# A change to a kernel

A Trainium2 kernel in raw Bass. Each change is traced through the code before it is run; then its result is given, and at the end why.

## The inputs

From the reference program:

~~~python
D_MODEL = 1024
BATCH = 1
SEQ = 256
DEPTH = 2
CHUNK = 64
HEAD_DIM = 64
N_HEADS_ATTN = 8
N_IDX_HEADS = 4
IDX_DIM = 64
TOPK_MAX = 256
Q_BLOCK = 64
N_HEADS_RET = 4
N_HEADS_MLSTM = 4
CONV_WIDTH = 4
ROPE_THETA = 10000.0
N_EXPERTS = 16
N_GROUPS = 4
EXPERTS_PER_GROUP = N_EXPERTS // N_GROUPS
TOP_K_EXPERTS = 2
D_FF_EXPERT = 256
LN_EPS = 1e-5
MIX_ATTN = N_HEADS_ATTN * HEAD_DIM
MIX_RET = N_HEADS_RET * HEAD_DIM
MIX_MLSTM = N_HEADS_MLSTM * HEAD_DIM
D_MIX = MIX_ATTN + MIX_RET + MIX_MLSTM
DEEPNORM_ALPHA = (2.0 * DEPTH) ** 0.25
DEEPNORM_BETA = (8.0 * DEPTH) ** -0.25
SPLIT_SIZES = (
    MIX_ATTN, MIX_ATTN, MIX_ATTN,
    N_IDX_HEADS * IDX_DIM, IDX_DIM, N_IDX_HEADS,
    MIX_RET, MIX_RET, MIX_RET, MIX_RET,
    MIX_MLSTM, MIX_MLSTM, MIX_MLSTM, MIX_MLSTM,
    N_HEADS_MLSTM, N_HEADS_MLSTM,
)
IN_PROJ_WIDTH = sum(SPLIT_SIZES)
SPLIT_OFFSETS = tuple(int(v) for v in np.cumsum((0,) + SPLIT_SIZES)[:-1])
SPLIT_POINTS = SPLIT_OFFSETS[1:]
BLOCK = 128
def setup_inputs(seed=0):
    out = dict(first_inputs(seed))
    for name, value in second_inputs(seed + 1).items():
        if name != "x":
            out[name + "_2"] = value
    return out
def setup_inputs(seed=0):
    import zlib
    import numpy as np
    out = dict(_drawn_inputs(seed))
    spreads = {}
    factors = {'i_bias': 64.0,
     'conv_b': 4.193,
     'lam_k1_2': 5.04,
     'lam_q2_2': 3.417,
     'lam_k2_2': 3.135,
     'gmlp_ln_b_2': 5.255,
     'swa_sinks_2': 4.212,
     'g_ple_gate_2': 4.403}
    for name, (base, spread) in spreads.items():
        noise = np.random.default_rng([zlib.crc32(name.encode()), seed]).standard_normal(out[name].shape)
        drawn = base * np.exp(spread * noise) if base else spread * noise
        out[name] = __import__('jax').numpy.asarray(drawn.astype(out[name].dtype))
    for name, factor in factors.items():
        out[name] = (out[name] * factor).astype(out[name].dtype)
    return out
~~~

## The kernel

This version passes the check below. Parts that the changes do not touch are left out, as marked.

~~~python
from contextlib import ExitStack
import concourse.bass as bass
from concourse import mybir
import numpy as np
F32 = mybir.dt.float32
F32R = mybir.dt.float32r
I32 = mybir.dt.int32
U32 = mybir.dt.uint32
ALU = mybir.AluOpType
ACT = mybir.ActivationFunctionType
AX = mybir.AxisListType
P = 128
D = 1024
SEQ = 256
TT = SEQ // P
KT = D // P
# ... lines 17 to 37 left out
NE = 16
NG = 4
EG = NE // NG
FE = 256
# ... lines 42 to 55 left out
DENSE = 2
BLOCKS = [(2, 3)] + [tuple(range(b * EG, b * EG + EG)) for b in range(1, NG + 1)]
NB = len(BLOCKS)
NU = BLOCKS[-1][-1] + 1
SLOTS = NB * P
def block_of(n):
    return n // EG
def next_features(n):
    return 1 if n == BLOCKS[0][0] else block_of(n) + 1 if 0 < block_of(n) < NB - 1 and n % EG == 1 else None
# ... lines 65 to 76 left out
EARLY_K = 1
# ... lines 78 to 92 left out
def ring_order():
    order = []
    for l, s in enumerate(FIRST):
        names = {0: "ada0 ada1 ada2 ada3 idx aq ada4 ak ada5 av ada6 mqk ada7 mvo rqk ada8 ada9 rvg wo0 wo1",
                 1: "idx aq ada4 ak ada5 av ada6 mqk ada7 mvo rqk ada8 ada9 rvg wo0 wo1"}[l].split()
        for n in range(NU):
            names.append(f"gu{n}")
# ... lines 100 to 102 left out
    for s in SECOND:
        order += [(s, n) for n in ["avcv", "aq", "ak", "buv", "cqk", "wo0", "wo1"]]
        order += [(s, f"gu{e}") for e in range(NF)] + [(s, "pg0"), (s, "pg1")]
# ... lines 106 to 111 left out
def first_down_order():
    return [(s, f"dn{n}") for s in FIRST for n in range(DENSE, NU)]
def transfers(stage, name):
    if name.startswith("gu") or name == "idx" or (stage[0] == "b" and name == "avcv"):
        return 2
    return 7 if stage[0] == "b" and name == "cqk" else 1
B_ADA, LN_MIX_G, LN_MIX_B, LN_FFN_G, LN_FFN_B = 0, 96, 112, 128, 144
G_MIX, G_FFN, G_PLE, B_SP, CONV_W, CONV_B = 160, 176, 192, 208, 216, 248
# ... lines 120 to 126 stand in the diff
C1 = {"decay": 0, "causal": NR * 384, "vis": NR * 384 + 256}
C1_W = NR * 384 + 256 + TT * SEQ
C2 = {"dist": 0, "wdist": TT * SEQ}
C2_W = 2 * TT * SEQ
def constants():
    p = np.arange(P)[:, None]
    j = np.arange(SEQ)[None, :]
    shared = np.zeros((P, C_SHARED), np.float32)
    shared[:, CONST["ident"]:CONST["ident"] + P] = np.eye(P)
    shared[:, CONST["invf"]:CONST["invf"] + HALF] = np.float32(10000.0) ** (
        -np.arange(HALF, dtype=np.float32) / np.float32(HALF))
    shared[:, CONST["first4"]:CONST["first4"] + NG] = np.arange(NG, 0, -1)
    shared[:, CONST["first16"]:CONST["first16"] + NE] = np.arange(NE, 0, -1)
    shared[:, CONST["before"]:CONST["before"] + P] = p < np.arange(P)[None, :]
# ... lines 141 to 146 stand in the diff
        decay = np.where(j >= p, np.exp(np.maximum(j - p, 0) * log_gamma), 0.0) * HD ** -0.5
        c1[:, h * 384:h * 384 + 256] = decay
        c1[:, h * 384 + 256:h * 384 + 384] = decay[:, :P]
    c1[:, C1["causal"]:C1["causal"] + SEQ] = np.where(j >= p, 0.0, -BIG)
    c2 = np.zeros((P, C2_W), np.float32)
    for t in range(TT):
        q = t * P + p
        c1[:, C1["vis"] + t * SEQ:C1["vis"] + (t + 1) * SEQ] = np.where(j < (q // 64 + 1) * 64, 0.0, -BIG)
        dist = np.abs(q - j)
        c2[:, t * SEQ:(t + 1) * SEQ] = dist
        c2[:, C2["wdist"] + t * SEQ:C2["wdist"] + (t + 1) * SEQ] = np.where(dist <= 128, dist, BIG)
    rows = np.zeros((NR, NR, P), np.float32)
    for h in range(NR):
        rows[h, h, :] = -1.0
    lam = np.array([[0.8 - 0.6 * np.exp(-0.3 * l), 0.2 + 0.6 * np.exp(-0.3 * l)] for l in range(DEPTH)], np.float32)
    return {"c_shared": shared, "c_first": c1, "c_second": c2, "c_rows": rows, "c_lam": lam}
class Done:
# ... lines 164 to 168 left out
    def step(self, name=None, stage=None):
        self.n += 1
        if name is not None:
            self.also(name, stage)
        return 1
# ... lines 174 to 177 left out
    def of(self, stage, name):
        return self.known[stage, name] if self.known else 1
    def at(self, by, name):
        return self.of(by.stage, name)
    def now(self):
        return self.n
class Ring:
    def __init__(self, sems, slots, order):
        self.sems, self.slots, self.order = sems, slots, order
        self.place = {key: c for c, key in enumerate(order)}
        self.count, total = {}, [0] * slots
        for c, (stage, name) in enumerate(order):
            total[c % slots] += 16 * transfers(stage, name)
            self.count[stage, name] = total[c % slots]
    def slot(self, stage, name):
        return self.place[stage, name] % self.slots
    def sem(self, stage, name):
        return self.sems[self.slot(stage, name)]
    def level(self, stage, name):
        return self.count[stage, name]
    def earlier(self, stage, name):
        c = self.place[stage, name] - self.slots
        return self.order[c] if c >= 0 else None
def program(nc, ins, out, known):
    ctx = ExitStack()
    with ctx:
# ... lines 204 to 212 left out
        slots_x = nc.dram_tensor("slots_x", (SLOTS, D), F32).ap()
        slots_y = nc.dram_tensor("slots_y", (SLOTS, D), F32).ap()
        slots_gate = nc.dram_tensor("slots_gate", (SLOTS, EG), F32).ap()
# ... lines 216 to 233 left out
        ex, ex_parts = sb_parts("ex", [P, 3, TT * FE])
        sact = ex[:, 0, :].rearrange("p (t f) -> p t f", t=TT)
        hid = ex[:, 1, :].rearrange("p (t f) -> p t f", t=TT)
        hidT = ex_parts[:, 2, :].rearrange("p (t f n) -> p t f n", t=TT, f=FE // P)
        prm = ex[:, 1, 0:2 * P].rearrange("p (a n) -> p a n", a=2)
        small = sb("small", [P, SMALL])
# ... lines 240 to 262 left out
        psum = ctx.enter_context(nc.psum_tensor("psum", [P, 8, N], F32))
        tensor_done, vector_done, scalar_done = sem("tensor_done"), sem("vector_done"), sem("scalar_done")
# ... lines 265 to 276 left out
        xg_landed, slot_gates_landed = sem("xg_landed"), sem("slot_gates_landed")
# ... lines 278 to 280 left out
        T = Done(tensor_done, known.get("T"))
        V = Done(vector_done, known.get("V"))
        A = Done(scalar_done, known.get("A"))
        S = Done(None, known.get("S"))
# ... lines 285 to 324 left out
        def take(name, reader, bank=None, pair=False):
            if bank is None:
                bank = turn[0] + (turn[0] % 2 if pair else 0)
                bank %= 6
                turn[0] = (bank + (2 if pair else 1)) % 6
            banks = (bank, bank + 1) if pair else (bank,)
            for done, stage, mark in dict.fromkeys(on_bank[b] for b in banks if b in on_bank):
                pe.wait_ge(done.sem, done.of(stage, mark))
            for b in banks:
                on_bank[b] = (reader, T.stage, ("read", name))
            bank_of[T.stage, name] = (bank, pair)
            return psum[:, bank:bank + 2, :] if pair else psum[:, bank, :]
        def bank(E, name):
            b, pair = bank_of[E.stage, name]
            return psum[:, b:b + 2, :] if pair else psum[:, b, :]
# ... lines 340 to 358 left out
        grow = ex.rearrange("p a n -> p (a n)").rearrange("p (r n) -> p r n", r=6)
# ... lines 360 to 374 left out
        own = ex[:, 1, 0:TT * P].rearrange("p (t n) -> p t n", t=TT)
        by_token = ex[:, 0, 0:SEQ]
        restart()
        w_hi = [buf(KT, N, of=arena_parts) for _ in range(2)]
        d_hi = [buf(FE // P, D, of=arena_parts) for _ in range(2)]
        hidT_lo = buf(TT, FE // P, P, of=arena_parts)
        assert used[0] <= tail, (used[0], tail)
        used[0] = free
        dense_hid = buf(DENSE, TT, FE)
        at_d = 2 * KT * N
        f_slots = [dring[:, i] for i in range(DS)] + [arena[:, at_d + i * FE // P * D:at_d + (i + 1) * FE // P * D].rearrange("p (f n) -> p f n", n=D) for i in range(FS - DS)]
        at_T = at_d + (FS - DS) * FE // P * D
# ... lines 387 to 392 stand in the diff
        y2m = arena[:, 2 * KT * N:2 * KT * N + TT * D].rearrange("p (t n) -> p t n", t=TT)
        used[0] = tail
        h_hi = (o_cat_parts[:, :, :].rearrange("p t (k n) -> p t k n", n=P),
                buf(TT, KT, P, of=arena_parts))
        h_hi3 = arena_parts[:, 2 * KT * N:2 * KT * N + TT * D].rearrange("p (t k n) -> p t k n", t=TT, n=P)
# ... lines 398 to 409 left out
        scores, biased, bmask, onehot, sel, gate = (sc(TT * NE) for _ in range(6))
        pairs, gsum, key4, t2 = sc(8 * 6), sc(8), sc(8), sc(TT)
        place, gate4, slot_gates, many, over_group = sc(8), sc(TT * EG), sc(NB * EG), sc(NG), sc(1)
# ... lines 413 to 418 left out
        c8 = ex[0:KT, 0, 0:P]
# ... lines 420 to 430 left out
        def transposed(tag, src, t, at, ready=None):
            lower, upper = take((tag, t, 0), V, at), take((tag, t, 1), A, at + 1)
            for k in (4, 5, 6, 7, 0, 1, 2, 3):
                if ready is not None and k % 4 == 0:
                    pe.wait_ge(vector_done, V.at(T, (*ready, k // 4)))
                last = nc.tensor.transpose((upper if k >= 4 else lower)[:, k % 4 * P:(k % 4 + 1) * P],
# ... lines 437 to 456 left out
        def token_product(ps, t, w, n, ks=range(KT)):
# ... lines 458 to 476 left out
        def transposed_parts(tag, src, t, at, before, mark):
            halves = [take((tag, t, h), V, at + h) for h in range(2)]
            pe.wait_ge(vector_done, V.of(before, mark))
# ... lines 480 to 483 left out
        def upper_product(ps, hi, t, name, w_of, rest, started=True):
# ... lines 485 to 525 left out
        def pe_experts(ne, stage):
            hi = h_hi[stage[0] == "b"]
            def gu(e, t, ks=range(KT)):
                if t:
                    pe.wait_ge(vector_done, V.at(T, ("hid", e - 1, 1)))
# ... lines 531 to 536 left out
                last.then_inc(tensor_done, T.step((f"gu{t}", e)))
            def tr(e, t):
                pe.wait_ge(vector_done, V.at(T, ("hid", e, t)))
# ... lines 540 to 565 left out
        def pe_first(l):
# ... lines 567 to 612 left out
            if l == 0:
                pe.wait_ge(vector_done, V.of("start", "cact"))
# ... lines 615 to 654 left out
                last.then_inc(tensor_done, T.step((name, "T", t)))
# ... lines 656 to 674 left out
            def gates_T():
                pe.wait_ge(vector_done, V.at(T, ("gates", 1)))
# ... lines 677 to 865 left out
            def router():
                ps = take("router", A, 4)
                for k in range(KT):
                    o = ps[:, 0:SEQ].rearrange("p (t n) -> p t n", t=TT)
                    nc.tensor.matmul(o, wr_hi_parts[:, k * NE:k * NE + P], h_hi[0][:, :, k, :], start=k == 0, stop=False)
                    nc.tensor.matmul(ps[:, 0:SEQ], wr_hi_parts[:, k * NE:k * NE + P], h_lo[:, k, :], start=False, stop=False)
                    last = nc.tensor.matmul(o, wr_parts[:, k * NE:k * NE + P], h_hi[0][:, :, k, :], start=False, stop=k == KT - 1)
# ... lines 873 to 890 left out
            for t in range(TT):
                last = nc.tensor.transpose(ps[:, t * NE:(t + 1) * NE], scoresT[:, t * P:(t + 1) * P], ident[0:NE, 0:NE])
            last.then_inc(tensor_done, T.step("scores"))
            first_half_gu(stage, 1, range(4)).then_inc(tensor_done, T.step(("gu", 0)))
            def ranks():
                pe.wait_ge(vector_done, V.at(T, "groups"))
                ps = take("ranks", V, 3)
                before = cshared[:, CONST["before"]:CONST["before"] + P]
                all_of = ones[:, 0:P]
                nc.tensor.matmul(ps[:, 0:NG], before, gsum[:, 0:NG], start=True, stop=True)
                nc.tensor.matmul(ps[:, NG:2 * NG], before, gsum[:, NG:2 * NG], start=True, stop=False)
                nc.tensor.matmul(ps[:, NG:2 * NG], all_of, gsum[:, 0:NG], start=False, stop=True)
                nc.tensor.matmul(ps[:, 2 * NG:3 * NG], all_of, gsum[:, 0:NG], start=True, stop=False)
                nc.tensor.matmul(ps[:, 2 * NG:3 * NG], all_of, gsum[:, NG:2 * NG], start=False, stop=True).then_inc(tensor_done, T.step("ranks"))
# ... lines 905 to 916 stand in the diff
                    if k % 4 == 0:
                        pe.wait_ge(vector_done, V.at(T, ("parts", n, k // 4)))
                    last = split_product(ps, h_hi[0][:, t, k, :], h_lo[:, k, t * P:(t + 1) * P],
                                         w[:, k, :], w_rest[:, k, 0:N], k == 0, k == KT - 1)
                return last
            def unit_gate_up(n):
                b = block_of(n)
                if n == BLOCKS[b][0]:
# ... lines 925 to 927 left out
                pe.wait_ge(vector_done, V.at(T, ("hid", n - 2) if n - 2 >= DENSE else ("up read", 1, n % 2)))
                pe.sem_inc(waited)
                gate_up(psum[:, n % 2, :], n, b % 2).then_inc(tensor_done, T.step(("gu", n)))
# ... lines 931 to 934 left out
            def unit_tr(n):
                pe.wait_ge(vector_done, V.at(T, ("hid", n)))
                hid_transposed(psum[:, 2 + n % 2, :], hid[:, n % 2, :], ("tr", n))
            def dense_tr(e, t):
                pe.wait_ge(vector_done, V.at(T, ("dense hid", e, t)))
                pe.sem_inc(waited)
                before = {(0, 0): ("hidT", NU - 3), (1, 0): ("hidT", NU - 2), (0, 1): ("hidT", NU - 1), (1, 1): ("dense hidT", 1, 0)}[e, t]
                pe.wait_ge(scalar_done, A.at(T, before))
                hid_transposed(psum[:, dense_bank(e, t), :], dense_hid[:, e, t, :], ("dense tr", e, t))
            def down(at, hT_of, w, first, final):
                for f in range(FE // P):
                    for h in range(2):
                        last = nc.tensor.matmul(psum[:, at + h, :], hT_of[:, f, :], w[:, f, h * N:(h + 1) * N],
                                                start=first and f == 0, stop=final and f == FE // P - 1)
                return last
            def unit_down(n):
# ... lines 951 to 955 left out
                down(at, plain_hidT[:, n % 2], f_slots[DF.slot(stage, f"dn{n}")], n == BLOCKS[b][0], n == BLOCKS[b][-1]).then_inc(tensor_done, T.step(("dn", n)))
                if n == BLOCKS[b][-1]:
                    on_bank[at], on_bank[at + 1] = (V, stage, ("out", b, 0)), (A, stage, ("out", b, 1))
            def dense_down(e, t):
# ... lines 960 to 966 left out
                pe.wait_ge(scalar_done, A.at(T, ("dense hidT", e, t)))
                down(4 + 2 * t, dense_hidT(e, t), dense_weights(stage)[:, e], e == 0, False).then_inc(tensor_done, T.step(("dense dn", e, t)))
            def joined(t):
                pe.wait_ge(y_gathered[t], 16 * (l + 1))
                for h in range(2):
                    last = nc.tensor.matmul(psum[:, 4 + 2 * t + h, :], ident, yg[:, t, h * N:(h + 1) * N], start=False, stop=True)
                last.then_inc(tensor_done, T.step(("joined", t)))
            ranks()
# ... lines 975 to 985 stand in the diff
                    slot_features(next_features(n))
                if n > DENSE:
                    unit_down(n - 1)
                unit_sum(n)
# ... lines 990 to 1004 left out
            T.also("dense")
            for t in range(TT):
                on_bank[t] = (V, stage, ("hid", NU - 2 + t))
                on_bank[3 - t] = (A, stage, ("dense hidT", t, 1))
# ... lines 1009 to 1093 left out
                last.then_inc(tensor_done, T.step((tag, "S", s)))
# ... lines 1095 to 1264 left out
        def ts(o, a, s1, s2, op0, op1=None):
            if op1 is None:
                return nc.vector.tensor_scalar(o, a, s1, None, op0)
            return nc.vector.tensor_scalar(o, a, s1, s2, op0, op1)
# ... lines 1269 to 1278 left out
        def ada(stage, name, s, before, early=None):
            first = 0 if early is None else EARLY_K
# ... lines 1281 to 1287 left out
            ts(a, w[:, first, 0:N], cact[:, first:first + 1], None, ALU.mult).then_inc(vector_done, V.step())
# ... lines 1289 to 1301 left out
        def sum_gate(c, ps, name, number):
            dve.wait_ge(tensor_done, T.at(V, ("sum", name)))
            dve.wait_ge(gate_bias_loaded, 16 * number)
# ... lines 1305 to 1327 left out
        def head_variance(name, hn, sq, hs, hv):
            vsum(hs, hn).then_inc(vector_done, V.step())
            dve.wait_ge(vector_done, V.now())
            ts(hs, hs, 1.0 / HD, None, ALU.mult).then_inc(vector_done, V.step())
# ... lines 1332 to 1338 left out
            ts(hv, hv, 1.0 / HD, LN_EPS, ALU.mult, ALU.add).then_inc(vector_done, V.step((name, "var")))
# ... lines 1340 to 1356 left out
        def moments(name, t):
# ... lines 1358 to 1361 left out
            ts(rstd[:, t:t + 1], agg[:, 2 * t + 1:2 * t + 2], LN_EPS, None, ALU.add).then_inc(vector_done, V.step((name, "var", t)))
            dve.wait_ge(vector_done, V.now())
        def normed(name, t):
# ... lines 1365 to 1367 left out
            for c in (1, 0):
                n = slice(c * N, (c + 1) * N)
                ts(x[:, t, n], x[:, t, n], agg[:, 2 * t:2 * t + 1], rstd[:, TT + t:TT + t + 1], ALU.subtract, ALU.mult).then_inc(vector_done, V.step(("xn", name, t, c)))
# ... lines 1371 to 1376 left out
        def modulated(tag, name, t, scale, shift=None):
            dve.wait_ge(tensor_done, T.at(V, (tag, t, 0)))
            ps = bank(V, (tag, t, 0))
            for k in range(4):
                o, a = hT[:, k, t * P:(t + 1) * P], ps[:, k * P:(k + 1) * P]
                if shift is None:
                    ts(o, a, scale[:, k:k + 1], None, ALU.mult).then_inc(vector_done, V.step((name, t, 0, k)))
                else:
                    ts(o, a, scale[:, k:k + 1], shift[:, k:k + 1], ALU.mult, ALU.add).then_inc(vector_done, V.step((name, t, 0, k)))
# ... lines 1386 to 1401 left out
        def chunk_rest(stage, name, q, n=N):
            k = slice(4 * q, 4 * q + 4)
            dve.wait_ge(scalar_done, A.of(stage, ("hi", name, q)))
            tt(g_rest(stage, name)[:, k, 0:n], gslot(stage, name)[:, k, 0:n], rounded(stage, name, q)[:, :, 0:n], ALU.subtract).then_inc(vector_done, V.step(("lo", name, q), stage))
        def weights_rest(e, qs=range(2)):
            w, w_rest, hi = gslot(V.stage, f"gu{e}"), g_rest(V.stage, f"gu{e}"), w_hi[e % 2]
            for q in qs:
                k = slice(q * KT // 2, (q + 1) * KT // 2)
                dve.wait_ge(scalar_done, A.at(V, ("w_hi", e, q)))
                tt(w_rest[:, k, 0:N], w[:, k, 0:N], hi[:, k, :], ALU.subtract).then_inc(vector_done, V.step(("parts", e, q)))
# ... lines 1412 to 1418 left out
        def dve_experts(ne, more):
            def scaled_hid(e, t):
                dve.wait_ge(scalar_done, A.at(V, ("silu", e, t)))
                stt(hid[:, t, :], psum[:, t, FE:2 * FE], scale[:, t:t + 1], sact[:, t, :], ALU.mult, ALU.mult).then_inc(vector_done, V.step(("hid", e, t)))
# ... lines 1423 to 1431 left out
        def parameter_columns():
# ... lines 1433 to 1436 left out
            for c in (8, 32):
                ts(bcol[:, :, c:c + 8], bcol[:, :, c:c + 8], 1.0, None, ALU.add).then_inc(vector_done, V.step())
            dve.wait_ge(vector_done, V.now())
        def rotation(t, cos):
# ... lines 1441 to 1449 left out
            if cos == 0:
                ts(ang, invf, posf[:, t:t + 1], None, ALU.mult).then_inc(vector_done, V.step())
                dve.wait_ge(vector_done, V.now())
            ts(k, ang, 1.0 / TWO_PI, 0.25 * cos, ALU.mult, ALU.add).then_inc(vector_done, V.step())
            dve.wait_ge(vector_done, V.now())
            ts(k, k, ROUND, None, ALU.add).then_inc(vector_done, V.step())
            dve.wait_ge(vector_done, V.now())
            ts(k, k, -ROUND, None, ALU.add).then_inc(vector_done, V.step())
# ... lines 1458 to 1463 left out
            ts(r, r, np.pi / 2 * cos, None, ALU.add).then_inc(vector_done, V.step())
            dve.wait_ge(vector_done, V.now())
            o = (cosf if cos else sinf)[:, t, HALF:HD]
            ts(o, r, -3.141592, 3.141592, ALU.max, ALU.min).then_inc(vector_done, V.step(("angle", t, cos)))
# ... lines 1468 to 1471 left out
        def rotation_tables(t):
            dve.wait_ge(scalar_done, A.at(V, ("trig", t)))
            nc.vector.tensor_copy(cosf[:, t, 0:HALF], cosf[:, t, HALF:HD]).then_inc(vector_done, V.step())
            ts(sinf[:, t, 0:HALF], sinf[:, t, HALF:HD], -1.0, None, ALU.mult).then_inc(vector_done, V.step())
            dve.wait_ge(vector_done, V.now())
        def dve_first(l):
# ... lines 1478 to 1500 left out
            else:
                scale, shift = folded["mix"]
                for t in range(TT):
                    dve.wait_ge(tensor_done, T.of(FIRST[l - 1], ("joined", t)))
# ... lines 1505 to 1513 left out
            slots = {}
            def rope_chunk(name, t, nh):
# ... lines 1516 to 1519 left out
                if i >= 3:
                    dve.wait_ge(tensor_done, T.at(V, (slots[i - 3][0], "T", slots[i - 3][1])))
                o = roped[:, i % 3, :]
                if name == "idx":
                    nc.vector.tensor_copy(iw[:, t * (NI + 2 * NR):(t + 1) * (NI + 2 * NR)], ps[:, IW - IQ:N_IDX]).then_inc(vector_done, V.step(("gates", t)))
# ... lines 1525 to 1530 left out
            def top_k(t):
# ... lines 1532 to 1545 left out
                ts(bias[:, t, 0:nk], w, -2.0e38, -BIG, ALU.is_gt, ALU.mult).then_inc(vector_done, V.step())
                dve.wait_ge(vector_done, V.now())
            def scale_iw(t):
                ts(iw_of[t], iw_of[t], (NI * HD) ** -0.5, None, ALU.mult).then_inc(vector_done, V.step())
# ... lines 1550 to 1583 left out
            def gate_rows():
                dve.wait_ge(tensor_done, T.at(V, "gatesT"))
                ps = bank(V, "gatesT")
                ts(g4[:, 0, :], ps[0:NR, 0:SEQ], ibias[0:NR, l:l + 1], None, ALU.add).then_inc(vector_done, V.step())
                dve.wait_ge(vector_done, V.now())
                ts(g4[:, 1, :], ps[0:NR, SEQ:2 * SEQ], fbias[0:NR, l:l + 1], None, ALU.add).then_inc(vector_done, V.step(("read", "gatesT")))
# ... lines 1590 to 1592 left out
                ts(g4[:, 1, :], g4[:, 1, :], 0.0, None, ALU.min).then_inc(vector_done, V.step())
                dve.wait_ge(vector_done, V.now())
            def conv(b):
# ... lines 1596 to 1599 left out
                ts(o, cin[:, b, 0:SEQ], taps[0], pcol[:, CONV_B + 4 * l + b:CONV_B + 4 * l + b + 1], ALU.mult, ALU.add).then_inc(vector_done, V.step())
# ... lines 1601 to 1727 left out
            weights_rest(0)
            scale, shift = folded["ffn"]
            if l == 0:
                dve.wait_ge(slots_filled, 16 * (NB + 1))
# ... lines 1732 to 1745 left out
            weights_rest(1)
            dve.wait_ge(tensor_done, T.at(V, "scores"))
            scores = bank(V, "scores")[:, 0:TT * NE]
            v3 = lambda a, n: a.rearrange("p (t n) -> p t n", n=n)
            tt(v3(biased, NE), v3(scores, NE), br[:, :].unsqueeze(1).to_broadcast([P, TT, NE]), ALU.add).then_inc(vector_done, V.step())
            dve.wait_ge(vector_done, V.now())
            b4, pr = v3(biased, EG), v3(pairs, 6)
# ... lines 1753 to 1762 left out
            def first_best(o, src, key, n, weights):
                vmax(t2, v3(src, n)).then_inc(vector_done, V.step())
                dve.wait_ge(vector_done, V.now())
                tt(v3(key, n), v3(src, n), over(t2, TT, n), ALU.is_equal).then_inc(vector_done, V.step())
# ... lines 1767 to 1769 left out
                vmax(t2, v3(key, n)).then_inc(vector_done, V.step())
                dve.wait_ge(vector_done, V.now())
                tt(v3(o, n), v3(key, n), over(t2, TT, n), ALU.is_equal).then_inc(vector_done, V.step())
                dve.wait_ge(vector_done, V.now())
            first4 = cshared[:, CONST["first4"]:CONST["first4"] + NG]
            first16 = cshared[:, CONST["first16"]:CONST["first16"] + NE]
            first_best(gsum, gsum, key4, NG, first4)
            V.also("groups")
# ... lines 1778 to 1784 stand in the diff
                    V.also(("dense hid", e, t))
            dense_up(0, 0)
            shared = lambda name, n: cshared[:, CONST[name]:CONST[name] + n]
            each_tile = lambda a: a.unsqueeze(1).to_broadcast([P, TT, NG])
            dve.wait_ge(tensor_done, T.at(V, "ranks"))
            ranks = bank(V, "ranks")
            stt(v3(place, NG), v3(ranks[:, 0:2 * NG], NG), float(P), each_tile(shared("past", NG)), ALU.is_ge, ALU.mult).then_inc(vector_done, V.step())
            dve.wait_ge(vector_done, V.now())
            tt(place, place, ranks[:, 0:2 * NG], ALU.add).then_inc(vector_done, V.step())
            dve.wait_ge(vector_done, V.now())
            tt(v3(place, NG), v3(place, NG), each_tile(shared("base", NG)), ALU.add).then_inc(vector_done, V.step())
            dve.wait_ge(vector_done, V.now())
            tt(place, place, gsum, ALU.mult).then_inc(vector_done, V.step())
# ... lines 1798 to 1803 stand in the diff
            dve.wait_ge(vector_done, V.now())
# ... lines 1805 to 1810 stand in the diff
            dve.wait_ge(vector_done, V.now())
            first_best(sel, bmask, onehot, NE, first16)
            stt(bmask, sel, -BIG, bmask, ALU.mult, ALU.add).then_inc(vector_done, V.step())
            dve.wait_ge(vector_done, V.now())
            first_best(biased, bmask, onehot, NE, first16)
            tt(sel, sel, biased, ALU.add).then_inc(vector_done, V.step())
            dve.wait_ge(vector_done, V.now())
            tt(gate, sel, scores, ALU.mult).then_inc(vector_done, V.step(("read", "scores")))
            dve.wait_ge(vector_done, V.now())
            vsum(t2, v3(gate, NE)).then_inc(vector_done, V.step())
            dve.wait_ge(vector_done, V.now())
            nc.vector.reciprocal(t2, t2).then_inc(vector_done, V.step())
            dve.wait_ge(vector_done, V.now())
            tt(v3(gate, NE), v3(gate, NE), over(t2, TT, NE), ALU.mult).then_inc(vector_done, V.step())
            dve.wait_ge(vector_done, V.now())
            by_member = gate.rearrange("p (t g j) -> p t j g", t=TT, g=NG)
# ... lines 1827 to 1841 stand in the diff
                    return
                kind, c = DURING[l][n - 2]
                name = during(l, n - 2)
                ps = psum[:, 2 + (n - 1) % 2, :]
                if c in GATES:
# ... lines 1847 to 1851 left out
            def unit_hid(n):
                dve.wait_ge(scalar_done, A.at(V, ("silu", n)))
                stt(hid[:, n % 2, :], psum[:, n % 2, FE:2 * FE], slot_gates[:, n:n + 1], sact[:, n % 2, :], ALU.mult, ALU.mult).then_inc(vector_done, V.step(("hid", n)))
            def block_out(b):
                if b or l:
                    dve.wait_ge(y_written, 16 * (NB * l + b))
# ... lines 1858 to 1866 stand in the diff
                if b and n == BLOCKS[b][0]:
                    block_out(b - 1)
                if n + 2 < NU:
                    weights_rest(n + 2, range(1, 2))
                if next_features(n) is not None:
                    slot_features(next_features(n))
                if n == DENSE:
# ... lines 1874 to 1877 left out
                if n == DENSE + 2:
# ... lines 1879 to 1883 left out
            block_out(NB - 1)
# ... lines 1885 to 1887 left out
        def scale_of(name, t):
            dve.wait_ge(scalar_done, A.at(V, (("scale", name), "ss", t)))
            ts(scale_var[:, t:t + 1], scale_ss[:, t:t + 1], 1.0 / D, RMS_EPS, ALU.mult, ALU.add).then_inc(vector_done, V.step((("scale", name), "var", t)))
# ... lines 1891 to 1894 left out
        def rms_var(name, t):
# ... lines 1896 to 1899 left out
            ts(rstd[:, t:t + 1], total, 1.0 / D, RMS_EPS, ALU.mult, ALU.add).then_inc(vector_done, V.step((name, "var", t)))
# ... lines 1901 to 1919 left out
        def dve_second(l):
# ... lines 1921 to 1923 left out
            def joined(t, h):
                if h == 0:
                    dve.wait_ge(tensor_done, T.of(FIRST[-1], ("joined", t)))
# ... lines 1927 to 1958 left out
            for t in range(TT):
                ts(own[:, t, :], ones[:, 0:P], scale[:, t:t + 1], None, ALU.mult).then_inc(vector_done, V.step("own" if t else None))
# ... lines 1961 to 1968 left out
            ts(subrow, subrow, lamc[:, 1:2], None, ALU.mult).then_inc(vector_done, V.step())
# ... lines 1970 to 1976 left out
            def gate_moments():
                for t in range(TT):
# ... lines 1979 to 1984 left out
                    ts(rstd[:, t:t + 1], agg[:, 2 * t + 1:2 * t + 2], RMS_EPS, None, ALU.add).then_inc(vector_done, V.step(("vn", "var") if t else None))
                    dve.wait_ge(vector_done, V.now())
            def gate_norm(t):
# ... lines 1988 to 1991 left out
                ts(vn[:, t, :], buv[:, t, GW:2 * GW], agg[:, 2 * t:2 * t + 1], rstd[:, TT + t:TT + t + 1], ALU.subtract, ALU.mult).then_inc(vector_done, V.step())
# ... lines 1993 to 1997 left out
            ts(nsinks, sinks, -1.0, None, ALU.mult).then_inc(vector_done, V.step())
# ... lines 1999 to 2021 left out
                dve.wait_ge(tensor_done, T.at(V, (tag, "S", s)))
# ... lines 2023 to 2043 left out
            def diff_read(t):
# ... lines 2045 to 2049 left out
                ts(second, second, lam, None, ALU.mult).then_inc(vector_done, V.step())
# ... lines 2051 to 2056 left out
            def diff_var(t):
# ... lines 2058 to 2064 left out
                ts(hv2[:, heads], hv2[:, heads], 1.0 / HD, RMS_EPS, ALU.mult, ALU.add).then_inc(vector_done, V.step(("diff", "var", t)))
# ... lines 2066 to 2196 left out
        def _(dve):
# ... lines 2198 to 2201 left out
            nc.vector.memset(wr[:, KT * NE:], 0.0).then_inc(vector_done, V.step("wr_pad"))
# ... lines 2203 to 2214 left out
        def rounded_weights(e, qs=range(2)):
            act.wait_ge(G.sem(A.stage, f"gu{e}"), G.level(A.stage, f"gu{e}"))
# ... lines 2217 to 2220 left out
        def rounded_half(stage, name, q, n=N):
            act.wait_ge(G.sem(stage, name), G.level(stage, name))
            before, done, mark = rounded_before(stage, name, q)
            act.wait_ge(done.sem, done.of(before, mark))
# ... lines 2225 to 2255 left out
        def act_experts(ne, more, scaled, between):
            def silu(e, t):
                act.wait_ge(tensor_done, T.at(A, (f"gu{t}", e)))
# ... lines 2259 to 2276 left out
        def act_first(l):
# ... lines 2278 to 2295 left out
                act.wait_ge(tensor_done, T.at(A, (name, "T", t)))
# ... lines 2297 to 2366 left out
            for s in range(len(ATT)):
# ... lines 2368 to 2376 left out
                if s == 3:
                    if l == 0:
                        act.wait_ge(tables_loaded, 16 * TABLES)
                        act.wait_ge(vector_done, V.of("start", "wr_pad"))
# ... lines 2381 to 2417 left out
            activate(scoresT, bank(A, "router")[0:NE, 0:SEQ], ACT.Sigmoid).then_inc(scalar_done, A.step("router"))
            A.also(("read", "router"))
            def dense_silu(e, t, done):
                act.wait_ge(tensor_done, T.at(A, done))
                activate(sact[:, t, :], psum[:, t, 0:FE], ACT.Silu).then_inc(scalar_done, A.step(("dense silu", e, t)))
            def unit_silu(n):
                act.wait_ge(tensor_done, T.at(A, ("gu", n)))
# ... lines 2425 to 2433 left out
            def slot_features(b):
                modulated_T(f"xg{b}", f"hg{b}", b % 2, *folded["ffn"], hi=h_hi[0])
            def block_out(b):
                if b or l:
                    act.wait_ge(y_written, 16 * (NB * l + b))
                act.wait_ge(tensor_done, T.at(A, ("dn", BLOCKS[b][-1])))
# ... lines 2440 to 2485 left out
        def act_second(l):
# ... lines 2487 to 2534 left out
            def quarter(name, n):
# ... lines 2536 to 2538 left out
                act.wait_ge(done.sem, done.of(before, mark))
# ... lines 2540 to 2708 left out
        def free_slot(stage, name):
            if G.earlier(stage, name) is not None:
                before, used = G.earlier(stage, name)
                done, mark = last_use(before, used)
                sp.wait_ge(done.sem, done.of(before, mark))
# ... lines 2714 to 2730 left out
        def load_down(stage, name, src):
# ... lines 2732 to 2734 left out
            elif DN.earlier(stage, name) is not None:
                before, used = DN.earlier(stage, name)
                sp.wait_ge(tensor_done, T.of(before, ("dn1", int(used[2:]))))
                sp.sem_inc(waited)
            load(dslot(stage, name), src, DN.sem(stage, name))
        def load_first_down(stage, n, src):
# ... lines 2741 to 2743 left out
            if DF.earlier(stage, f"dn{n}") is not None:
                before, used = DF.earlier(stage, f"dn{n}")
                sp.wait_ge(tensor_done, T.of(before, ("dn", int(used[2:]))))
                sp.sem_inc(waited)
            load(f_slots[DF.slot(stage, f"dn{n}")], src, DF.sem(stage, f"dn{n}"))
# ... lines 2749 to 2753 left out
        def sp_first(l):
# ... lines 2755 to 2767 left out
            for name in names[:names.index("gu0")]:
# ... lines 2769 to 2785 left out
                if name == "ak":
                    if l:
# ... lines 2788 to 2790 left out
                        sp.wait_ge(y_written, 16 * NB * l)
# ... lines 2792 to 2829 left out
            load(dense_weights(stage), ins["w_down"][l:l + 1, 0:DENSE].rearrange("a e (f p) n -> p (a e) f n", p=P), G.sem(stage, "dd"))
            if l == DEPTH - 1:
                load_first(SECOND[0])
        def sp_second(l):
# ... lines 2834 to 2844 left out
            if l == 0:
                sp.wait_ge(tensor_done, T.of(FIRST[-1], (f"xg{NB - 1}", (NB - 1) % 2, 0)))
                load(cblock[:, 0:C2_W], ins["c_second"], const_loaded)
                sp.wait_ge(tensor_done, T.of(FIRST[-1], "dense"))
            else:
                sp.wait_ge(tensor_done, T.of(SECOND[l - 1], ("pg", 1, 1)))
# ... lines 2851 to 2863 left out
            else:
                sp.wait_ge(vector_done, V.of(SECOND[l - 1], ("x", "ple", 1)))
# ... lines 2866 to 2873 left out
            for e in range(NF):
                load_halves(stage, f"gu{e}", by_row(wf[:, e * FE:(e + 1) * FE]), by_row(wf[:, DFF + e * FE:DFF + (e + 1) * FE]))
# ... lines 2876 to 2885 left out
        def pool_first(l):
            stage = FIRST[l]
            Q.begin(stage)
            if l == 0:
# ... lines 2890 to 2892 left out
                for b in range(NB):
                    nc.gpsimd.dma_start(slots_x[b * P:(b + 1) * P, :], x[:, b % TT, :]).then_inc(slots_filled, 16)
                with nc.allow_non_contiguous_dma("four gates a slot"):
                    nc.gpsimd.dma_start(slots_gate.rearrange("(b p) j -> p b j", p=P), x[:, 0, 0:NB * EG].rearrange("p (b j) -> p b j", j=EG)).then_inc(slots_filled, 16)
                pool.wait_ge(slots_filled, 16 * (NB + 1))
            pool.wait_ge(vector_done, V.at(Q, "dest"))
# ... lines 2899 to 2912 stand in the diff
            for t in range(TT):
                nc.gpsimd.indirect_dma_start(yg[:, t, :], None, slots_y, bass.IndirectOffsetOnAxis(ap=dest[:, t:t + 1], axis=0)).then_inc(y_gathered[t], 16)
        @block.gpsimd
        def _(pool):
            Q.begin("start")
# ... lines 2918 to 2920 left out
        def _(sp):
# ... lines 2922 to 2928 left out
            sp.wait_ge(vector_done, V.of(SECOND[-1], ("x", "ple", 0)))
            sp.dma_start(token_major(out)[:, 0, :], x[:, 0, :]).then_inc(stored, 16)
            for c in range(2):
                n = slice(c * N, (c + 1) * N)
                sp.wait_ge(vector_done, V.of(SECOND[-1], ("x", "ple", 1, c)))
# ... lines 2934 to 2941 left out
def kernel(**inputs):
    import concourse.bacc as _bacc
    from concourse.bass_utils import run_bass_kernel_spmd as _run
    arrays = {f"in_{n}": np.ascontiguousarray(inputs[n]) for n in _INS}
# ... lines 2946 to 2956 left out
~~~

## The check

Each version is built for the chip and then run in the instruction-level simulator with its race detector on. The run must end, and the outputs must be finite and agree with the reference within bounds. A version can fail by a data race, a semaphore race, a deadlock, NaN or inf, wrong values, a read of memory that it has not written, or a refusal by the build. The simulator fills memory that was never written with NaN and refuses most reads of bytes that still belong to an earlier tile. The race detector takes semaphore waits and drains, with what follows from them, as order. Queue order serves between TensorE's matmuls and transposes, except in the row-tile case below; on another engine it does not order a compute instruction's write after an earlier compute instruction's read, whatever the distance. It also counts as data races, when nothing orders them, two engines on one PSUM bank and 32-partition quadrant, reads included; two matmuls from different row tiles of one tiling mode into one bank and quadrant; and two Pool instructions in which different Q7 cores both read or both write the same 16 partitions, the cores being counted from each operand's start partition. A wait on an engine's compute instruction covers its earlier compute instructions. Most reads of SBUF or PSUM bytes last written under another tensor's name are refused, padding included.

## Change 1, to the kernel above

~~~diff
--- before.py
+++ after.py
@@ -120,7 +120,7 @@
 CONST = {}
 _at = 0
 for _name, _w in (("ident", P), ("invf", HALF), ("first4", NG), ("first16", NE), ("before", P), ("base", NG),
-                  ("past", NG), ("number", NG), ("shared", 0)):
+                  ("past", NG), ("number", NG), ("column", P), ("shared", 0)):
     CONST[_name] = _at
     _at += _w
 C_SHARED = _at
@@ -141,6 +141,7 @@
     shared[:, CONST["base"]:CONST["base"] + NG] = P * np.arange(NG)
     shared[:, CONST["past"]:CONST["past"] + NG] = (NG - 1) * P - P * np.arange(NG)
     shared[:, CONST["number"]:CONST["number"] + NG] = np.arange(NG)
+    shared[:, CONST["column"]:CONST["column"] + P] = np.arange(P)
     c1 = np.zeros((P, C1_W), np.float32)
     for h in range(NR):
         log_gamma = np.log1p(-(2.0 ** (-5.0 - h)))
@@ -387,6 +388,7 @@
         first_hidT = [arena[:, at_T + i * FE:at_T + (i + 1) * FE].rearrange("p (f n) -> p f n", n=P) for i in range(2)]
         yg = arena[:, 2 * KT * N:2 * KT * N + TT * D].rearrange("p (t n) -> p t n", t=TT)
         xg, yout = cblock[:, 0:D], cblock[:, 1152:1152 + D]
+        first_slots = ex[:, 1, 0:TT * P].rearrange("p (t n) -> p t n", t=TT)
         plain_hidT = ex[:, 2, :].rearrange("p (t f n) -> p t f n", t=TT, f=FE // P)
         used[0] = tail
         y2, pTT = buf(TT, D), buf(PLE // P, SEQ)
@@ -905,12 +907,27 @@
             def slot_features(b):
                 t, at = b % 2, 6 - 2 * (b % 2)
                 lower, upper = take((f"xg{b}", t, 0), V, at), take((f"xg{b}", t, 1), A, at + 1)
-                pe.wait_ge(xg_landed, 16 * (NB * l + b + 1))
+                pe.wait_ge(xg_landed, 16 * ((NB - 1) * l + b))
                 pe.sem_inc(waited)
                 for k in (4, 5, 6, 7, 0, 1, 2, 3):
                     last = nc.tensor.transpose((upper if k >= 4 else lower)[:, k % 4 * P:(k % 4 + 1) * P], xg[:, k * P:(k + 1) * P], ident)
                     if k % 4 == 3:
                         last.then_inc(tensor_done, T.step((f"xg{b}", t, k // 4)))
+            def first_features():
+                lower, upper = take(("xg0", 0, 0), V, 6), take(("xg0", 0, 1), A, 7)
+                pe.wait_ge(vector_done, V.at(T, "first slots"))
+                for k in (4, 5, 6, 7, 0, 1, 2, 3):
+                    for t in range(TT):
+                        last = nc.tensor.matmul((upper if k >= 4 else lower)[:, k % 4 * P:(k % 4 + 1) * P], x[:, t, k * P:(k + 1) * P], first_slots[:, t, :],
+                                                start=t == 0, stop=t == TT - 1)
+                    if k % 4 == 3:
+                        last.then_inc(tensor_done, T.step(("xg0", 0, k // 4)))
+            def first_gates():
+                pe.wait_ge(vector_done, V.at(T, "gates of slots"))
+                ps = take("slot gates", V, 5)
+                for t in range(TT):
+                    last = nc.tensor.matmul(ps[:, 0:EG], first_slots[:, t, :], gate4[:, t * EG:(t + 1) * EG], start=t == 0, stop=t == TT - 1)
+                last.then_inc(tensor_done, T.step("slot gates"))
             def gate_up(ps, n, t, ks=range(KT)):
                 w, w_rest = w_hi[n % 2], g_rest(stage, f"gu{n}")
                 for k in ks:
@@ -975,11 +992,11 @@
             pe.wait_ge(vector_done, V.at(T, ("up read", 0, 0)))
             pe.sem_inc(waited)
             gate_up(psum[:, 0, :], 1, 0).then_inc(tensor_done, T.step(("gu0", 1)))
+            first_features()
             pe.wait_ge(vector_done, V.at(T, ("up read", 0, 1)))
             pe.sem_inc(waited)
-            gate_up(psum[:, 1, :], 1, 1, range(6))
-            slot_features(0)
-            gate_up(psum[:, 1, :], 1, 1, range(6, KT)).then_inc(tensor_done, T.step(("gu", 1)))
+            gate_up(psum[:, 1, :], 1, 1).then_inc(tensor_done, T.step(("gu", 1)))
+            first_gates()
             for n in range(DENSE, NU - 1):
                 unit_gate_up(n)
                 if next_features(n) is not None:
@@ -1778,7 +1795,7 @@
             def dense_up(e, t):
                 dve.wait_ge(scalar_done, A.at(V, ("dense silu", e, t)))
                 o, up = dense_hid[:, e, t, :], psum[:, t, FE:2 * FE]
-                if (e, t) == (0, 0):
+                if e == 0:
                     tt(o, up, sact[:, t, :], ALU.mult).then_inc(vector_done, V.step(("up read", e, t)))
                 else:
                     stt(o, up, gate[:, t * NE + e:t * NE + e + 1], sact[:, t, :], ALU.mult, ALU.mult).then_inc(vector_done, V.step(("up read", e, t)))
@@ -1798,6 +1815,8 @@
             dve.wait_ge(vector_done, V.now())
             vsum(t2, v3(place, NG)).then_inc(vector_done, V.step())
             dve.wait_ge(vector_done, V.now())
+            for t in range(TT):
+                ts(first_slots[:, t, :], shared("column", P), t2[:, t:t + 1], None, ALU.is_equal).then_inc(vector_done, V.step("first slots" if t else None))
             nc.vector.tensor_copy(dest[:, :], t2).then_inc(vector_done, V.step("dest"))
             dve.wait_ge(vector_done, V.now())
             stt(many, ranks[:, 2 * NG:3 * NG], float(P), shared("number", NG), ALU.is_gt, ALU.mult).then_inc(vector_done, V.step(("read", "ranks")))
@@ -1805,6 +1824,7 @@
             vsum(over_group, many).then_inc(vector_done, V.step())
             dve.wait_ge(vector_done, V.now())
             nc.vector.tensor_copy(og_tile[:, :], over_group).then_inc(vector_done, V.step("og"))
+            dense_up(0, 1)
             ts(key4, gsum, -1.0, BIG, ALU.add, ALU.mult).then_inc(vector_done, V.step())
             dve.wait_ge(vector_done, V.now())
             tt(v3(bmask, EG), b4, over(key4, 8, EG), ALU.add).then_inc(vector_done, V.step())
@@ -1827,15 +1847,17 @@
             slot4 = v3(gate4, EG)
             vsum(slot4[:, :, 0:DENSE], by_member[:, :, 0:DENSE, 1:NG]).then_inc(vector_done, V.step())
             vsum(slot4[:, :, DENSE:EG], by_member[:, :, DENSE:EG, :]).then_inc(vector_done, V.step("gates of slots"))
-            ts(dense_hid[:, 0, 0, :], dense_hid[:, 0, 0, :], gate[:, 0:1], None, ALU.mult).then_inc(vector_done, V.step(("dense hid", 0, 0)))
-            dense_up(0, 1)
-            weights_rest(2)
+            for t in range(TT):
+                ts(dense_hid[:, 0, t, :], dense_hid[:, 0, t, :], gate[:, t * NE:t * NE + 1], None, ALU.mult).then_inc(vector_done, V.step(("dense hid", 0, t)))
             dense_up(1, 0)
             def slot_features(b):
                 modulated(f"xg{b}", f"hg{b}", b % 2, scale, shift)
                 features_rest(f"hg{b}", b % 2, h_hi[0])
             slot_features(0)
+            weights_rest(2)
             dense_up(1, 1)
+            dve.wait_ge(tensor_done, T.at(V, "slot gates"))
+            nc.vector.tensor_copy(slot_gates[:, 0:EG], bank(V, "slot gates")[:, 0:EG]).then_inc(vector_done, V.step(("read", "slot gates")))
             weights_rest(3)
             def read_sum(n):
                 if n - 2 not in DURING[l]:
@@ -1858,9 +1880,12 @@
                 dve.wait_ge(tensor_done, T.at(V, ("dn", BLOCKS[b][-1])))
                 dve.sem_inc(waited)
                 nc.vector.tensor_copy(yout[:, 0:N], psum[:, 6 - 2 * (b % 2), :]).then_inc(vector_done, V.step(("out", b, 0)))
-            dve.wait_ge(slot_gates_landed, 16 * (l + 1))
             for n in range(DENSE, NU):
                 b = block_of(n)
+                if n == DENSE:
+                    dve.wait_ge(vector_done, V.at(V, ("read", "slot gates")))
+                if n == BLOCKS[1][0]:
+                    dve.wait_ge(slot_gates_landed, 16 * (l + 1))
                 unit_hid(n)
                 if n + 2 < NU:
                     weights_rest(n + 2, range(1))
@@ -2899,14 +2924,14 @@
             for t in range(TT):
                 nc.gpsimd.indirect_dma_start(slots_x, bass.IndirectOffsetOnAxis(ap=dest[:, t:t + 1], axis=0), x[:, t, :], None).then_inc(x_scattered, 16)
             pool.wait_ge(x_scattered, 16 * TT * (l + 1))
-            nc.gpsimd.dma_start(xg, slots_x[0:P, :]).then_inc(xg_landed, 16)
+            nc.gpsimd.dma_start(xg, slots_x[P:2 * P, :]).then_inc(xg_landed, 16)
             pool.wait_ge(vector_done, V.at(Q, "gates of slots"))
             for t in range(TT):
                 nc.gpsimd.indirect_dma_start(slots_gate, bass.IndirectOffsetOnAxis(ap=dest[:, t:t + 1], axis=0), gate4[:, t * EG:(t + 1) * EG], None).then_inc(gates_scattered, 16)
             pool.wait_ge(gates_scattered, 16 * TT * (l + 1))
             with nc.allow_non_contiguous_dma("four gates a slot"):
-                nc.gpsimd.dma_start(slot_gates.rearrange("p (b j) -> p b j", j=EG), slots_gate.rearrange("(b p) j -> p b j", p=P)).then_inc(slot_gates_landed, 16)
-            for b in range(1, NB):
+                nc.gpsimd.dma_start(slot_gates[:, EG:].rearrange("p (b j) -> p b j", j=EG), slots_gate[P:, :].rearrange("(b p) j -> p b j", p=P)).then_inc(slot_gates_landed, 16)
+            for b in range(2, NB):
                 pool.wait_ge(tensor_done, T.at(Q, (f"xg{b - 1}", (b - 1) % 2, 0)))
                 nc.gpsimd.dma_start(xg, slots_x[b * P:(b + 1) * P, :]).then_inc(xg_landed, 16)
             pool.wait_ge(y_written, 16 * NB * (l + 1))
~~~

### Trace

1. Hunks in order.
 - `CONST` gains "column" (128 columns), so `cshared` grows 512 bytes per partition, and `constants()` fills it with 0..127 on every row.
 - `first_slots` names `ex[:, 1, 0:256]`.
 - PE: the `xg_landed` level becomes 16*((NB-1)*l+b). New `first_features` uses banks 6 and 7, and new `first_gates` uses bank 5. `gate_up(psum[:, 1, :], 1, 1)` is no longer split.
 - DVE: `dense_up(0, 1)` is ungated and moved up. One-hots are written, and both `dense_hid[:, 0, t]` are scaled later. `weights_rest(2)` moves down, and bank 5 is copied to `slot_gates[:, 0:4]`.
 - DVE: the `slot_gates_landed` wait moves to n == 4.
 - Pool: the first `xg` load is block 1, the gates load covers blocks 1..4, and the loop runs over 2..4.

2. Is "column" right? `np.arange(P)` assigned into a [128, 128] area broadcasts along rows, so column j holds j on all partitions. The name stands before "shared", which has width 0, and `C_SHARED` follows from `_at`. The growth is 512 bytes. The total space cannot be formed.

3. Does the one-hot name block 0? For group g and rank r below 128, place is r + 128g. For r of 128 or more, `past` adds 384-128g, giving r + 384, at least 512. Multiplied by the one-hot `gsum` and summed, `t2` is the token's slot. Slots 0..127 are group 0's first 128, which is block 0, units (2, 3). The counts are exact in fp32, so `is_equal` with 0..127 is exact. A token with slot 130 gets a zero row, as it should.

4. Shapes of the features product. The stationary operand is `x[:, t, k*P:(k+1)*P]`, 128 tokens by 128 features. The moving one is `first_slots[:, t, :]`, 128 tokens by 128 slots. The output is features by slots, the layout the transpose of `xg` gave. For each k, t=0 starts and t=1 stops before the next k starts in that bank. The next start clears bits, not data, and the earlier pair is complete, so the sums stand. Empty slots hold 0 instead of filler; after modulation they are finite and their gate sums to 0.

5. Gates product: `first_slots[:, t, :]` transposed times `gate4[:, t*4:t*4+4]` gives slots by 4. `slot_gates[:, n:n+1]` for n=2,3 reads columns 2 and 3, the members j=2,3. `gate4` comes from two `vsum`s, the second marked "gates of slots", and PE waits for that mark. Operands are SBUF, output PSUM.

6. Who else uses `ex[:, 1, 0:256]`? It is `hid[:, 0, :]`. `unit_hid(2)` overwrites it, but DVE has by then passed `dve.wait_ge(tensor_done, T.at(V, "slot gates"))`, which covers both PE readers. For layer 1, the old unit transposes on PE precede "ranks", which DVE awaited before writing the one-hots. `grow` also covers these bytes; its users are left out. `sact` in row 0 is already written in this phase, but that does not prove row 1 free, so this remains a small open point.

7. RAW on `first_slots` and `t2`: DVE waits after `vsum(t2, ...)`, then writes the two tiles, the second marked "first slots", and PE waits on that. The next writer of `t2` is in `first_best`, after several `wait_ge(vector_done, V.now())`. Closed.

8. Does `x` change while PE reads it? PE starts after "first slots", later than the normalised writes that the scatter also reads. DVE units start after "slot gates", so later DVE writes follow the reads. An Activation write after `unit_silu(2)` follows ("gu", 2), issued after the features.

9. Banks 6 and 7: `take` awaits their readers. If one were ("read", "scores"), that mark needs `dense_up(0, 1)`, then silu (0, 1), then a tile-1 gate-up product for expert 0, issued before `ranks()`. No cycle follows.

10. Bank 5: `take("slot gates", V, 5)` awaits the old reader, and records ("read", "slot gates"), which DVE steps. Next, at n=2, `slot_features(1)` takes 4 and 5 and waits for that read. DVE reaches it after `dense_up(1, 1)`, needing ("gu", 1), issued before `first_gates`. No cycle, no shared access.

11. Bank 1: PE waits for ("up read", 0, 1) before the whole `gate_up`. DVE reaches that mark without waiting for anything PE issues later: "og", then silu (0, 1). Silu (1, 1) overwrites `sact[:, 1]` only after ("gu", 1), which follows that wait.

12. Does writing block 0's features overwrite tile 0 of `h_hi[0]` and `h_lo` while read? `first_features` stands after ("gu0", 1) on PE. The wait for ("xg0", 0, ...) covers that product on both DVE and Activation. The remaining product reads tile 1 only.

13. `dense_hid[:, 0, t]`: tile 1 now takes the `tt` branch, and its "dense hid" mark comes from the new `ts`. Tile 0's comes from the same loop, so each is stepped once. Both ungated writes and `gate` precede awaited DVE steps. `gate[:, t*NE]` is column 0 and 16, expert 0 of each tile. The second expert still takes `stt` and `V.also`.

14. `weights_rest(2)` after `slot_features(0)`: DVE now waits for Activation's features first. Those depend on PE's xg0, which depends only on "first slots" and bank readers. `unit_gate_up(2)` needs the parts of unit 2, and is issued after `first_gates`. Part of the Activation order is left out; no printed wait there ahead of the features needs `weights_rest(2)`.

15. `xg_landed`: four loads per layer. Layer 0 has b=1→16, b=2→32, b=4→64; layer 1 has b=1→80, b=4→128. Load b=2 waits on ("xg1", 1, 0), the k=3 mark, last of its eight transposes. The first load happens at the same point as the old block 0 load, so `cblock` is overwritten no earlier.

16. `slot_gates`: the DMA writes columns 4..19 from 512 rows, 4 blocks by 4, while DVE writes 0..3; the bytes are disjoint. Old-layer reads precede "gates of slots". Unit 2 has a wait on the DVE copy, and unit 4 waits 16*(l+1) on the DMA. Units 2 and 3 need no DMA column.

17. No failure was found. The riskiest access is the one-hot write in `ex[:, 1]`, shared with `hid`; the wait on T "slot gates" closes its later side, while `grow`'s unseen users remain the doubt. The forecast is a pass, with lesser doubts about 512 bytes of space and the unseen Activation order.

Verdict before the run: it passes the check (chance of passing: 85 in 100).

### Result

The version passed the check.

## Why change 1 passed

A near version failed with a data race:

~~~text
RaceCondition: Single-core race (core 0)
READ(small) without proper synchronization with prior op WRITE(small) which is DVE instruction #409, but this READ is only synchronized with DVE instructions through #407.
Prior Instruction I-8101 : DVE TensorCopy wait:S[tensor_done]>=110 out=[dt.float32@small_set+512:[[736, 128], [1, 4]]] in=[dt.float32@psum_set+2560:[[4096, 128], [1, 4]]]  update:S[vector_done]++1
[cut]
~~~

From that version to this one:

~~~diff
--- before.py
+++ after.py
@@ -1883,4 +1883,6 @@
             for n in range(DENSE, NU):
                 b = block_of(n)
+                if n == DENSE:
+                    dve.wait_ge(vector_done, V.at(V, ("read", "slot gates")))
                 if n == BLOCKS[1][0]:
                     dve.wait_ge(slot_gates_landed, 16 * (l + 1))
~~~

The easiest place to break is `slot_gates[:, 0:EG]`. Block 0's gates now come from a DVE `tensor_copy` out of PSUM, and DVE soon reads them back as the scalar `slot_gates[:, n:n+1]` in `unit_hid(2)`. Only `weights_rest(3)` is issued between them, and its waits are on Activation.

The added `dve.wait_ge(vector_done, V.at(V, ("read", "slot gates")))` at `n == DENSE` orders copy before read. It also serves unit 3, which follows it.

The near version lacks only that wait. Its message names the DVE TensorCopy #409, which writes `[1, 4]` of `small` from PSUM, and a READ synchronized only through #407. The reader is not named; it is likely the multiply of `unit_hid(2)`. The message shows the rule: DVE queue order does not count as order for this read after write.

The vector engine page says the DRAIN does not make a same-engine read-after-write safe, but also that one intervening DVE op removed the stale read. Two subtractions of `weights_rest(3)` intervene, so harm on a chip is doubtful (not run).

Units from 4 on read DMA-filled columns, behind `slot_gates_landed`. The rest holds too: `first_slots` is written before the "first slots" mark that PE awaits, and overwritten only after PE's "slot gates".

The trace in hindsight. The forecast was right. Step 16 met the deciding place with "Unit 2 has a wait on the DVE copy", though it gave that wait few words. Step 17 is false in its ranking: "The riskiest access is the one-hot write in `ex[:, 1]`"; the near version's race was on the copy into `small`, which the added wait at `n == DENSE` orders. The loads of step 15 recount correctly: four per layer, ending at 64 and 128.

Steps 6, 8, 12 and 14 rest partly on left-out lines: the users of `grow`, later writers of `x`, and the Activation order. The pass settles these doubts for the simulator, along with the 512 bytes of space in step 2.

To carry over. When values that arrived by DMA are instead copied by the Vector engine and then read by that same engine as a scalar operand, check for a wait on the copy's own semaphore step or a later one of that engine, or an explicit drain, before the first read.
